# A change to a kernel

A Trainium2 kernel in raw Bass. Each change is traced through the code before it is run; then its result is given, and at the end why.

## The inputs

From the reference program:

~~~python
D_MODEL = 2048
BATCH = 1
SEQ = 256
DEPTH = 1
N_META = 16
RWKV_HEAD = 64
RWKV_HEADS = D_MODEL // RWKV_HEAD
RWKV_DIM = RWKV_HEADS * RWKV_HEAD
DECAY_LORA = 96
ICL_LORA = 96
GATE_LORA = 256
DECAY_SCALE = math.exp(-0.5)
GN_EPS = 64e-5
POOL_WINDOWS = (2, 4, 8, 16)
POOL_GROUPS = len(POOL_WINDOWS)
POOL_DIM = D_MODEL // 2
POOL_GROUP_DIM = POOL_DIM // POOL_GROUPS
N_BRANCHES = 2
RWKV_SPLITS = (RWKV_DIM, RWKV_DIM, RWKV_DIM, DECAY_LORA, ICL_LORA, GATE_LORA)
RWKV_COLS = sum(RWKV_SPLITS)
IN_COLS = RWKV_COLS + POOL_DIM + N_BRANCHES * D_MODEL
PEER_HEADS = 8
PEER_TOPK = 16
N_KEYS = 128
N_EXPERTS = N_KEYS * N_KEYS
PEER_KEY_DIM = 256
PEER_HALF = PEER_KEY_DIM // 2
PEER_BLOCK = 128
DN_ALPHA = (2.0 * DEPTH) ** 0.25
DN_BETA = (8.0 * DEPTH) ** -0.25
LN_EPS = 1e-5
kernel_name = 'hybrid_rwkv7_pool_peer_deepnorm'
_drawn_inputs = setup_inputs
def setup_inputs(seed: int = 0) -> dict:
    key = jax.random.key(seed)
    ks = iter(jax.random.split(key, 40))
    nrm = lambda shape, scale: jax.random.normal(next(ks), shape, jnp.float32) * scale
    uni = lambda shape, lo, hi: jax.random.uniform(next(ks), shape, jnp.float32, lo, hi)
    L, D = DEPTH, D_MODEL
    return {
        'x': nrm((BATCH, SEQ, D), 1.0),
        'meta_tokens': nrm((N_META, D), 1.0),
        'ln_in_g': 1.0 + nrm((D,), 0.05),
        'ln_in_b': nrm((D,), 0.05),
        'w_in': nrm((L, D, IN_COLS), D ** -0.5),
        'mu_shift': uni((L, RWKV_COLS), 0.0, 1.0),
        'w0': uni((L, RWKV_DIM), -4.0, 2.0),
        'w_w2': nrm((L, DECAY_LORA, RWKV_DIM), DECAY_LORA ** -0.5),
        'a0': nrm((L, RWKV_DIM), 0.5),
        'w_a2': nrm((L, ICL_LORA, RWKV_DIM), ICL_LORA ** -0.5),
        'w_g2': nrm((L, GATE_LORA, RWKV_DIM), GATE_LORA ** -0.5),
        'k_k': 0.85 + nrm((L, RWKV_DIM), 0.05),
        'k_a': 1.0 + nrm((L, RWKV_DIM), 0.05),
        'r_k': nrm((L, RWKV_HEADS, RWKV_HEAD), 0.1),
        'gn_g': 1.0 + nrm((L, RWKV_DIM), 0.05),
        'gn_b': nrm((L, RWKV_DIM), 0.05),
        'w_pool': nrm((L, POOL_GROUPS, POOL_GROUP_DIM, POOL_GROUP_DIM), POOL_GROUP_DIM ** -0.5),
        'pool_scale': 1.0 + nrm((L, POOL_DIM), 0.1),
        'b_gate': nrm((L, N_BRANCHES, D), 0.1),
        'w_branch_a': nrm((L, RWKV_DIM, D), RWKV_DIM ** -0.5),
        'w_branch_b': nrm((L, POOL_DIM, D), POOL_DIM ** -0.5),
        'w_out': nrm((L, D, D), DN_BETA * D ** -0.5),
        'ln1_g': 1.0 + nrm((L, D), 0.05),
        'ln1_b': nrm((L, D), 0.05),
        'w_q_peer': nrm((L, D, PEER_HEADS * PEER_KEY_DIM), D ** -0.5),
        'sub_keys': nrm((L, 2, N_KEYS, PEER_HALF), PEER_HALF ** -0.5),
        'u_table': nrm((L, N_EXPERTS, D), D ** -0.5),
        'v_table': nrm((L, N_EXPERTS, D), DN_BETA),
        'ln2_g': 1.0 + nrm((L, D), 0.05),
        'ln2_b': nrm((L, D), 0.05),
    }
def setup_inputs(seed=0):
    import zlib
    import numpy as np
    out = dict(_drawn_inputs(seed))
    spreads = {}
    factors = {}
    for name, (base, spread) in spreads.items():
        noise = np.random.default_rng([zlib.crc32(name.encode()), seed]).standard_normal(out[name].shape)
        drawn = base * np.exp(spread * noise) if base else spread * noise
        out[name] = __import__('jax').numpy.asarray(drawn.astype(out[name].dtype))
    for name, factor in factors.items():
        out[name] = (out[name] * factor).astype(out[name].dtype)
    return out
~~~

## The kernel

This version passes the check below. Parts that the changes do not touch are left out, as marked.

~~~python
import concourse.bass as bass
from concourse import mybir
from contextlib import ExitStack
import numpy as np
F32 = mybir.dt.float32
I32 = mybir.dt.int32
U32 = mybir.dt.uint32
F32R = mybir.dt.float32r
ALU = mybir.AluOpType
ACT = mybir.ActivationFunctionType
AX = mybir.AxisListType
P = 128
D = 2048
KT = D // P
META = 16
SEQ = 256
T = META + SEQ
TT = SEQ // P
HEAD = 64
PAIRS = D // P
CH = 64
NCH = 5
TP = NCH * CH
PAD = TP - T
DECAY_LORA = ICL_LORA = 96
GATE_LORA = 256
DECAY = float(np.exp(-0.5))
# ... lines 28 to 47 left out
HALF = CH // 2
ROW_ALIGN = 512
def constants():
    both = np.zeros((P, NKEPT + NCONST), np.float32)
    kept, c = both[:, :NKEPT], both[:, NKEPT:]
    p, s = np.arange(P)[:, None], np.arange(P)[:, None] % CH
    kept[:, C_ID:C_ID + P] = np.eye(P)
    c[:, C_ONES:C_ONES + P] = p // HEAD == np.arange(P)[None] // HEAD
    c[:, C_SCAN:C_SCAN + TP] = np.arange(TP)[None] % CH != 0
    t = np.arange(CH)[None]
    c[:, C_SU:C_SU + CH] = s < t
    c[:, C_IU:C_IU + CH] = s <= t
    u, q = np.arange(HALF)[None], np.arange(P)[:, None] % HALF
    c[:, C_M1:C_M1 + HALF] = (q % 2 == 0) & (u == q + 1)
    c[:, C_M1 + HALF:C_M1 + CH] = u == q
    c[:, C_IST:C_IST + CH] = s == t
    c[:, C_LEV:C_LEV + CH] = (s // HALF == t // HALF) & (s < t)
    for i in range(1, LEVELS):
        b = 1 << i
        c[:, C_LEV + CH * i:C_LEV + CH * (i + 1)] = (s // b % 2 == 1) & (t // b == s // b - 1)
    c[:, C_CEN:C_CEN + CH] = (s == t) - 1.0 / HEAD
# ... lines 69 to 71 left out
(V_MUR, V_MUK, V_MUV, V_W0, V_A0, V_KK, V_KA, V_RK, V_GNG, V_GNB, V_BG0, V_BG1,
 V_OMR, V_OMK, V_OMV, V_W0H, V_A0H, V_KAH, V_KAC) = range(19)
NRAW, NVEC = 12, 19
class Core:
# ... lines 76 to 91 left out
    def ps(self, name, shape, ctx):
        return ctx.enter_context(self.nc.psum_tensor(name, shape, F32))
    def open_weights(self, w, ctx):
# ... lines 95 to 99 left out
        self.halves = [(W, h, i * D + b * P) for b in range(PAIRS) for i in range(3) for h in range(2)]
# ... lines 101 to 105 left out
    def open_routing(self):
# ... lines 107 to 109 left out
        self.rs = self.over("norm_rs", [P, TT, 4], small + 224)
# ... lines 111 to 123 left out
        self.ef, self.ex = self.over("expert_sides", [P, 2, TOPK], small + 640), self.over("expert_f", [P, TOPK], small + 768)
# ... lines 125 to 164 left out
    def round_half(self, act, g):
        wait(act, self.s_used, g - 2)
        act.wait_ge(self.s_raw[g % 3], 16 * (g // 3) + 16)
        self.nc.scalar.copy(self.w_high[g % 3][:].bitcast(F32R), self.w_raw[g % 3][:]).then_inc(self.s_rounded, 1)
# ... lines 169 to 171 left out
def wait(eng, sem, value):
    if not isinstance(value, int) or value > 0:
        eng.wait_ge(sem, value)
# ... lines 175 to 178 left out
def split(nc, high, low, x):
# ... lines 180 to 185 left out
        mm = nc.tensor.matmul(out, a.bitcast(F32R), b.bitcast(F32R), start=start and n == 0, stop=stop and n == 2)
    return mm
def front_stage(k, w):
    nc = k.nc
    with ExitStack() as ctx:
# ... lines 191 to 195 left out
        stats, mv, rs = sb("ln_stats", [P, 3, 4, 6]), sb("ln_mean_var", [P, 3, 2]), sb("ln_rstd", [P, 3, 2])
# ... lines 197 to 205 left out
        pp = [k.ps(f"lora_project{i}", [P, T], ctx) for i in range(4)]
        s_meta, s_x = k.sem("in_meta"), [k.sem("in_x0"), k.sem("in_x1")]
        s_id, s_gb_raw, s_gb_turn, s_gb = k.sem("in_identity"), k.sem("in_ln_rows"), k.sem("in_ln_turned"), k.sem("in_ln_vectors")
        s_const, s_zero, s_raw, s_pv, s_om = (k.sem(f"in_{n}") for n in ("const", "zero", "raw", "vectors_turned", "one_minus_mu"))
# ... lines 210 to 237 left out
        def _(pool):
# ... lines 239 to 248 left out
            for r in rows:
                done = 0
                while done < r.shape[0]:
                    n = min(r.shape[0] - done, P - at % P)
                    pool.dma_start(raw[at % P:at % P + n, at // P, :], r[done:done + n, :]).then_inc(s_raw, 16)
                    done, at = done + n, at + n
# ... lines 255 to 258 left out
        def _(pe):
# ... lines 260 to 317 left out
            for kt in range(KT):
# ... lines 319 to 321 left out
                mm = product(nc, k.project[0][:, 0:T], (k.w_high[g][:, kh, :], k.w_rest[g][:, kh, :]),
# ... lines 323 to 326 left out
        def _(act):
# ... lines 328 to 336 left out
            def round_lora(g, own=slice(0, POOL0 - LORA0)):
                act.wait_ge(s_w[g], 16)
                return nc.scalar.copy(lhigh[:, QK * g:QK * g + QK, own].bitcast(F32R), lraw[:, QK * g:QK * g + QK, own])
# ... lines 340 to 342 left out
            nc.scalar.activation(scrap, k.h[:, 0, :], ACT.Copy, accum_out=total).then_inc(s_sum, 1)
            act.wait_ge(s_sum, 1)
            nc.scalar.activation(minus_mean, total, ACT.Copy, scale=-1.0 / D).then_inc(s_sum, 1)
            root(0)
            act.wait_ge(s_sum, 2)
            nc.scalar.activation(scrap, k.h[:, 0, :], ACT.Square, bias=minus_mean, accum_out=squares).then_inc(s_squares, 1)
# ... lines 349 to 351 left out
            nc.scalar.activation(shift, minus_mean, ACT.Copy, scale=rs[:, 1, 1:2]).then_inc(s_first_root, 1)
            act.wait_ge(s_first_root, 2)
            for q in range(4):
                x = k.h[:, 0, 512 * q:512 * q + 512]
                nc.scalar.activation(x, x, ACT.Identity, scale=rs[:, 1, 1:2], bias=shift).then_inc(s_first, 1)
                if q == 1:
                    act.wait_ge(s_gb_turn, 1)
                    nc.scalar.copy(gb[:], pv[:, 256:256 + 2 * KT]).then_inc(s_gb, 1)
            root(1)
            act.wait_ge(s_gb, 1)
            for n, (t, q) in enumerate(PIECES):
# ... lines 363 to 371 left out
                for j in range(4):
                    kt = 4 * q + j
                    ins = nc.scalar.activation(turned[t][:, kt, :], tp[(n + 1) % 3][:, j * P:(j + 1) * P], ACT.Identity,
                                               scale=gb[:, kt:kt + 1], bias=gb[:, KT + kt:KT + kt + 1])
# ... lines 376 to 379 left out
            def own(n):
# ... lines 381 to 383 left out
                nc.scalar.activation(k.lora[0:c, i, :], pp[i][0:c, :], ACT.Copy, scale=k.om_lora[0:c, i:i + 1]).then_inc(s_own, 1)
# ... lines 385 to 398 left out
        def _(dve):
# ... lines 400 to 463 left out
            v.tensor_copy(k.vec[:, 0:8, :], pv[:, 0:P].rearrange("p (v r) -> p v r", r=16))
            v.tensor_copy(k.vec[:, 8:NRAW, :], pv[:, P:P + 64].rearrange("p (v r) -> p v r", r=16))
# ... lines 466 to 468 left out
            v.tensor_scalar(k.vec[:, V_OMR:V_OMV + 1, :], k.vec[:, V_MUR:V_MUV + 1, :], -1.0, 1.0, ALU.mult, ALU.add)
            v.tensor_scalar(k.vec[:, V_W0H:V_A0H + 1, :], k.vec[:, V_W0:V_A0 + 1, :], 0.5, None, ALU.mult)
            v.tensor_scalar(k.vec[:, V_KAH, :], k.vec[:, V_KA, :], 0.5, None, ALU.mult)
            v.tensor_scalar(k.vec[:, V_KAC, :], k.vec[:, V_KA, :], -0.5, 1.0, ALU.mult, ALU.add)
            for g in range(3):
                k.rest_half(dve, g)
            def mix(n):
# ... lines 476 to 478 left out
                v.scalar_tensor_tensor(out=k.lora[0:c, i, 1:T], in0=pp[i][0:c, 0:T - 1], scalar=k.mu_lora[0:c, i:i + 1],
                                       in1=k.lora[0:c, i, 1:T], op0=ALU.mult, op1=ALU.add).then_inc(s_mix, 1)
            def residual(g, op, t):
                v.tensor_tensor(k.h[:, t, :], k.h[:, t, :], g, op)
            dve.wait_ge(s_wide, 32)
            dve.wait_ge(s_turn, 1 + 4 * TT)
            residual(gam, ALU.mult, 0)
            mix(0)
            residual(gam, ALU.mult, 1)
            mix(1)
            d()
            residual(bet, ALU.add, 0)
            mix(2)
# ... lines 492 to 516 stand in the diff
CARRIED = (1, 2, 3)
STREAM = ("split", "f", "e")
def schedule(order, units):
    for b in range(-1, PAIRS + 5):
        for name, i, stage in order:
            p = b - stage
            if 0 <= p < (PAIRS + 5 if name in STREAM else PAIRS):
                units[name](i, p, p % 2)
def pool_window(nc, a, scratch, length):
    n, d = nc.vector, nc.vector.drain
    x, size, c0, at = a, 1, 0, 0
    d()
    while size < length:
        y = scratch[at]
        n.tensor_tensor(y[:, c0 + size:T], x[:, c0 + size:T], x[:, c0:T - size], ALU.add)
        d()
        x, c0, size, at = y, c0 + size, 2 * size, 1 - at
    return n.scalar_tensor_tensor(out=a[:, META:], in0=x[:, META:T], scalar=1.0 / length, in1=a[:, META:], op0=ALU.mult, op1=ALU.subtract)
def rwkv_stage(k, w):
    nc = k.nc
    with ExitStack() as ctx:
# ... lines 538 to 544 left out
        sg, am, cs, csm = sb("decay_sigmoid", [P, TP]), sb("rate", [P, TP]), sb("decay_sum", [P, TP]), sb("decay_sum_prev", [P, TP])
        pe_, pi, pm = sb("decay_prod", [P, TP]), sb("decay_prod_inv", [P, TP]), sb("decay_prod_prev", [P, TP])
        kn, sq, rn = sb("k_for_norm", [P, TP]), sb("k_square", [P, TP]), sb("k_rnorm", [P, TP])
        k2, t1, rk = sb("k_mixed", [P, TP]), sb("k_scale", [P, TP]), sb("r_k_prod", [P, TP])
        gate, bon = three("gate", [P, SEQ]), three("bonus", [P, SEQ])
        ast, rst = two("A_st", [P, NCH, CH]), three("R_st", [P, NCH, CH])
        bst, kst, vst = (sb(n, [P, NCH, CH]) for n in ("B_st", "K_st", "V_st"))
        ends = two("chunk_decay", [P, NCH])
        ltd, lto, zs = (sb(n, [P, NCH, CH]) for n in ("LT_diag", "LT_off", "Z_st"))
        xs, yz = sb("X_blocks", [P, NCH, HALF]), sb("Y_LX_blocks", [P, 2, NCH, HALF])
        yb, lx = yz[:, 0], yz[:, 1]
        mt, ys = two("MT_st", [P, NCH, CH]), two("Y_st", [P, NCH, CH])
        rbk, tok = two("RBKT_st", [P, 8, CH]), two("BKV_by_token", [P, 3 * NCH - 2, CH])
        rhs, u, spc, s = sb("rhs", [P, CH]), sb("U", [P, CH]), sb("S_decayed", [P, CH]), two("S", [P, CH])
        yc, ysq, rstd = sb("y", [P, SEQ]), sb("y_square", [P, SEQ]), sb("y_rstd", [P, SEQ])
        pr = k.project
        low = k.ps("low_rank", [P, 512], ctx)
        inv = [k.ps(f"invert{i}", [P, 512], ctx) for i in range(3)]
        ch = [k.ps(f"chain{i}", [P, 512], ctx) for i in range(2)]
        c3 = lambda t, n=CH: t.rearrange("p (c t) -> p c t", t=n)
        names = ("lora_w", "own", "shifted", "lora_mm", "sig", "csum", "exps",
# ... lines 566 to 573 stand in the diff
        turn, center = k.const[:, C_IST:C_IST + CH], k.const[:, C_CEN:C_CEN + CH]
        upper, lower = k.const[:, C_BLK:C_BLK + 1], k.const[:, C_BLK + 1:C_BLK + 2]
        heads = (slice(0, HEAD), slice(HEAD, P))
        real = slice(PAD, TP)
        flat = lambda t: t[:].rearrange("p c t -> p (c t)")[:, real]
        rhs_ps, u_ps, var_ps = ch[0][:, 0:CH], ch[0][:, CH:2 * CH], ch[0][:, 256:512]
        s_ps, y_ps = inv[0][:, TP:TP + CH], ch[1][:, P:P + SEQ]
        def mask(c0, n):
            return k.const[:, c0:c0 + CH].rearrange("p (c t) -> p c t", c=1).to_broadcast((P, n, CH))
        def block_mask(c0, n):
            return k.const[:, c0:c0 + HALF].rearrange("p (c t) -> p c t", c=1).to_broadcast((P, n, HALF))
        def by_head(out, wts, x, start=True, stop=True):
            for h in heads:
                mm = nc.tensor.matmul(out[h], wts[h], x[h], start=start, stop=stop)
            return mm
        def by_token(par, n, c):
            return tok[par][:, n * (NCH - 1) + c, :]
        def chunks(i):
            return range(1 if (1 << i) >= META else 0, NCH)
# ... lines 593 to 595 left out
        def _(sp):
            for b in range(PAIRS):
# ... lines 598 to 603 left out
            for g in range(PAIRS * 6, k.merge_at + GATES + 3):
                k.load_half(sp, g)
        @block.gpsimd
        def _(pool):
            for t in (*ast, bst, kst, vst):
                nc.gpsimd.memset(t[:, 0, 0:PAD], 0.0).then_inc(q["zero"], 1)
            nc.gpsimd.memset(eps[:], GN_EPS).then_inc(q["zero"], 1)
        @block.tensor
        def _(pe):
            at, lead = [KT], [KT]
            def f(n, b, par):
                for _ in range(n):
# ... lines 616 to 627 left out
                    mm = product(nc, pr[tile % 2][:, 0:T - t0], (k.w_high[g % 3][:, kh, :], k.w_rest[g % 3][:, kh, :]),
                                 (k.hT_high[:, kt, t0:T], k.hT[:, kt, t0:T]), kt == 0, kt == KT - 1)
# ... lines 630 to 632 left out
            def lw(_, p, par):
# ... lines 634 to 636 left out
                nc.tensor.matmul(low[:, 0:T], ww2[:], k.lora[0:DECAY_LORA, 0, :], start=True, stop=True).then_inc(q["lora_mm"], 1)
            def la(_, p, par):
                wait(pe, q["sig"], p * 3 + 1)
                nc.tensor.matmul(low[:, 0:T], wa2[:], k.lora[0:ICL_LORA, 1, :], start=True, stop=True).then_inc(q["lora_mm"], 1)
            def lg(_, p, par):
                wait(pe, q["sig"], p * 3 + 2)
                for j in range(2):
                    mm = nc.tensor.matmul(low[:, 0:SEQ], wg2[:, j, :], k.lora[:, 2 + j, META:T], start=(j == 0), stop=(j == 1))
                mm.then_inc(q["lora_mm"], 1)
            def nm(_, p, par):
                wait(pe, q["sig"], p * 3 + 3)
                wait(pe, q["ksq"], p + 1)
                nc.tensor.matmul(low[:, 0:T], ones, sq[:, real], start=True, stop=True).then_inc(q["norm"], 1)
            def bo(_, p, par):
# ... lines 651 to 665 stand in the diff
                for n, lhs in enumerate((bst, kst)):
                    for c in range(1, NCH):
                        m = n * (NCH - 1) + c - 1
                        mm = by_head(inv[1][:, m * CH:(m + 1) * CH], lhs[:, c, :], rst[p % 3][:, c, :])
                mm.then_inc(q["gram2"], 1)
            order = [(n, c) for n in range(3) for c in range(NCH if n == 2 else NCH - 1)]
            def t(j, p, par):
                if j:
                    wait(pe, q["tok"], p * 2 + j)
                else:
                    wait(pe, q["st"], p + 1)
                    wait(pe, q["vst"], p + 1)
                for m, (n, c) in enumerate(order[8 * j:8 * j + 8]):
                    mm = by_head(low[:, m * CH:(m + 1) * CH], (bst, kst, vst)[n][:, c, :], center if n == 2 else turn)
                mm.then_inc(q["tok_mm"], 1)
            def Z(i, p, par):
# ... lines 682 to 687 left out
                if i == LEVELS - 1:
                    wait(pe, q["off"], p + 1)
                for c in chunks(i):
                    mm = by_head(inv[2][:, c * HALF:(c + 1) * HALF], (lto if i == LEVELS - 1 else ltd)[:, c, :], xs[:, c, :])
                mm.then_inc(q["Z"], 1)
            def T_(i, p, par):
                wait(pe, q["Zst"], p * 5 + i)
                wait(pe, q["Y"], p * LEVELS + i)
                if i == 1:
                    wait(pe, q["rbr"], p + 1)
                for c in chunks(i):
                    if i in CARRIED:
                        mm = by_head(inv[1][:, c * CH:(c + 1) * CH], zs[:, c, :], yz[:, :, c, :])
                    else:
                        mm = by_head(inv[1][:, c * HALF:(c + 1) * HALF], zs[:, c, :], yb[:, c, :])
                mm.then_inc(q["WT"], 1)
# ... lines 704 to 709 stand in the diff
                    output(c - 1, p, par)
                if c:
                    wait(pe, q["S"], p * 4 + c)
                    mm = by_head(rhs_ps, ast[par][:, c, :], s[c % 2], start=False)
                mm.then_inc(q["rhs"], 1)
            def output(c, p, par):
                if c == 1:
                    wait(pe, q["Yc"], p)
                y = y_ps[:, (c - 1) * CH:c * CH]
                by_head(y, s[c % 2], rst[p % 3][:, c, :], stop=False)
                by_head(y, by_token(par, 2, c), rbk[par][:, NCH - 2 + c, :], start=False, stop=False)
                by_head(y, u, rbk[par][:, c - 1, :], start=False).then_inc(q["Yo"], 1)
            def u_(c, p, par):
                wait(pe, q["rhsc"], p * 5 + c + 1)
                wait(pe, q["Y"], p * LEVELS + LEVELS)
                by_head(u_ps, ys[par][:, c, :], rhs).then_inc(q["U"], 1)
            def s_(c, p, par):
                wait(pe, q["Uc"], p * 5 + c + 1)
                if c < NCH - 1:
                    if c == 0:
                        wait(pe, q["off"], min(p + 2, PAIRS))
                    by_head(s_ps, by_token(par, 1, c), by_token(par, 2, c), stop=False)
                    by_head(s_ps, by_token(par, 0, c), u, start=False).then_inc(q["Snew"], 1)
                else:
                    output(c, p, par)
            def gv(_, p, par):
                wait(pe, q["sqr"], p + 1)
                nc.tensor.matmul(var_ps, ones, ysq[:], start=True, stop=True).then_inc(q["var"], 1)
            schedule(PE_ORDER, {"f": f, "lw": lw, "la": la, "lg": lg, "nm": nm, "bo": bo, "gr": gr, "rb": rb, "t": t,
                                "Z": Z, "T": T_, "r": r_, "u": u_, "s": s_, "gv": gv})
            f(3 * KT, PAIRS + 5, 0)
        @block.scalar
        def _(act):
            def sp_(u, b, par):
                if 3 <= b * 6 + u < k.merge_at + 2:
                    k.round_half(act, b * 6 + u)
            def e(i, p, par):
                if p >= PAIRS:
                    return
                o = (V_OMR, V_OMK, V_OMV)[i]
                t = (r, kx, v)[i][par]
                if i == 0:
                    wait(act, q["st"], p - 1)
                    wait(act, q["rst"], p - 1)
                wait(act, k.s_used, p * 6 + 2 * i + 2)
                nc.scalar.activation(t[:, real], pr[(3 * p + i) % 2][:, 0:T], ACT.Copy, scale=k.vec[:, o, p:p + 1]).then_inc(q["own"], 1)
            def kn_(_, p, par):
                wait(act, q["shifted"], p * 3 + 3)
                wait(act, q["st"], p)
                nc.scalar.activation(kn[:, real], kx[par][:, real], ACT.Copy, scale=k.vec[:, V_KK, p:p + 1])
            def sq_(_, p, par):
# ... lines 761 to 774 stand in the diff
                nc.scalar.activation(sg[:, real], low[:, 0:T], ACT.Tanh, scale=0.5, bias=k.vec[:, V_W0H, p:p + 1]).then_inc(q["sig"], 1)
                wait(act, q["sig"], p * 3 + 1)
                nc.scalar.activation(sg[:, real], sg[:, real], ACT.Copy, scale=0.5, bias=0.5).then_inc(q["sg"], 1)
            def la(_, p, par):
                wait(act, q["st"], p)
                wait(act, q["lora_mm"], p * 3 + 2)
                nc.scalar.activation(am[:, real], low[:, 0:T], ACT.Tanh, scale=0.5, bias=k.vec[:, V_A0H, p:p + 1]).then_inc(q["sig"], 1)
            def lg(_, p, par):
# ... lines 783 to 793 stand in the diff
                wait(act, q["st"], p)
                wait(act, q["norm"], p + 1)
                nc.scalar.activation(rn[:, real], low[:, 0:T], ACT.Sqrt).then_inc(q["nroot"], 1)
            def ab(_, p, par):
                wait(act, q["shifted"], p * 3 + 3)
                wait(act, q["tok"], p * 2)
                nc.scalar.copy(flat(vst), v[par][:, real]).then_inc(q["vst"], 1)
            def t(j, p, par):
                wait(act, q["tok_mm"], p * 2 + j + 1)
                n = min(8, 3 * NCH - 2 - 8 * j) * CH
                dst = tok[par][:].rearrange("p a b -> p (a b)")[:, 8 * j * CH:8 * j * CH + n]
                nc.scalar.copy(dst, low[:, 0:n]).then_inc(q["tok"], 1)
# ... lines 806 to 814 stand in the diff
            def y(_, p, par):
                wait(act, q["done"], p)
                wait(act, q["Yo"], p * 4 + 4)
                nc.scalar.activation(ysq[:], y_ps, ACT.Square).then_inc(q["sqr"], 1)
                nc.scalar.copy(yc[:], y_ps).then_inc(q["Yc"], 1)
            def lo(_, p, par):
                wait(act, q["Z"], p * 2)
                wait(act, q["maskT"], p + 1)
                nc.scalar.activation(lto[:], c3(inv[0][:, 0:TP]), ACT.Copy, scale=upper).then_inc(q["off"], 1)
            def yf(_, p, par):
                wait(act, q["Y"], p * LEVELS + LEVELS - 1)
                nc.scalar.activation(ys[par][:, :, 0:HALF], yb[:], ACT.Copy, scale=upper)
                nc.scalar.activation(ys[par][:, :, HALF:CH], yb[:], ACT.Copy, scale=lower).then_inc(q["Yfull"], 1)
            def gv(_, p, par):
                wait(act, q["done"], p)
                wait(act, q["var"], p + 1)
                nc.scalar.activation(rstd[:], var_ps, ACT.Sqrt, scale=1.0 / HEAD, bias=eps[:, 0:1]).then_inc(q["vsqrt"], 1)
                if p == PAIRS - 1:
                    k.round_half(act, k.merge_at + 2)
                    k.round_half(act, k.merge_at + 3)
            def ge(_, p, par):
# ... lines 836 to 842 stand in the diff
        @block.vector
        def _(dve):
            d, n = nc.vector.drain, nc.vector
            def rest(u, b, par):
                if 3 <= b * 6 + u < k.merge_at + 2:
                    k.rest_half(dve, b * 6 + u)
            def window(j):
                pool_window(nc, k.pool_in[:, j, :], r, POOL_WINDOWS[j // 2])
            def e(i, p, par):
                tile = 3 * p + i
                if p >= PAIRS:
                    if tile < k.merge_at // 2:
                        dve.wait_ge(k.s_used, 2 * tile + 2)
                        n.tensor_copy(k.pool_in[:, tile - 3 * PAIRS, :], pr[tile % 2][:, 0:T]).then_inc(q["shifted"], 1)
                    if (p - PAIRS, i) in WINDOWS_AT:
                        for j in range(2):
                            window(2 * WINDOWS_AT.index((p - PAIRS, i)) + j)
# ... lines 860 to 863 left out
                n.scalar_tensor_tensor(out=t, in0=pr[tile % 2][:, 0:T - 1], scalar=k.vec[:, m, p:p + 1], in1=t,
                                       op0=ALU.mult, op1=ALU.add).then_inc(q["shifted"], 1)
            def la(_, p, par):
                wait(dve, q["sg"], p + 1)
                n.tensor_tensor_scan(cs[:, real], k.const[:, C_SCAN + PAD:C_SCAN + TP], sg[:, real], 0.0, ALU.mult, ALU.add)
                d()
                n.tensor_tensor(csm[:, real], cs[:, real], sg[:, real], ALU.subtract).then_inc(q["csum"], 1)
            def lk(_, p, par):
                wait(dve, q["rate"], p + 1)
                n.tensor_tensor(k2[:, real], kx[par][:, real], t1[:, real], ALU.mult)
                d()
                n.scalar_tensor_tensor(out=rk[:, CH:TP], in0=r[par][:, CH:TP], scalar=k.vec[:, V_RK, p:p + 1], in1=k2[:, CH:TP],
                                       op0=ALU.mult, op1=ALU.mult).then_inc(q["rk"], 1)
            def nr(_, p, par):
                d()
                wait(dve, q["nroot"], p + 1)
                n.tensor_scalar(rn[:, real], rn[:, real], 1e-12, None, ALU.max)
                d()
                n.reciprocal(rn[:, real], rn[:, real])
            def bo(_, p, par):
                wait(dve, q["bonus"], p + 1)
                n.tensor_tensor(bon[p % 3][:], low[:, 0:SEQ], v[par][:, CH:TP], ALU.mult).then_inc(q["bonr"], 1)
            def ks(_, p, par):
                d()
                wait(dve, q["exps"], p + 1)
                n.tensor_tensor(flat(kst), k2[:, real], pi[:, real], ALU.mult).then_inc(q["kst"], 1)
            def rs(_, p, par):
                wait(dve, q["exps"], p + 1)
                wait(dve, q["Yo"], (p - 1) * 4)
                n.tensor_tensor(rst[p % 3][:, 1:], c3(r[par][:, CH:TP]), c3(pe_[:, CH:TP]), ALU.mult).then_inc(q["rst"], 1)
            def kb(_, p, par):
                d()
                n.tensor_tensor(kn[:, real], kn[:, real], rn[:, real], ALU.mult)
                d()
                n.scalar_tensor_tensor(out=k2[:, real], in0=am[:, real], scalar=1.0, in1=kn[:, real], op0=ALU.add, op1=ALU.mult)
                n.tensor_tensor(flat(ast[par]), kn[:, real], pm[:, real], ALU.mult)
# ... lines 900 to 905 stand in the diff
                wait(dve, q["gram"], p * 2 + 2)
                n.tensor_tensor(mt[par][:], c3(inv[2][:, 0:TP]), mask(C_SU, NCH), ALU.mult).then_inc(q["mtr"], 1)
            def rb(_, p, par):
                wait(dve, q["gram2"], p + 1)
                n.tensor_tensor(rbk[par][:], c3(inv[1][:]), mask(C_IU, 8), ALU.mult).then_inc(q["rbr"], 1)
            def Z(i, p, par):
                if i == 0:
                    d()
                    n.tensor_tensor(yb[:], ltd[:, :, 0:HALF], ltd[:, :, HALF:CH], ALU.add)
                    d()
                    n.tensor_tensor(yb[:], yb[:], block_mask(C_M1, NCH), ALU.mult)
                    d()
                    n.tensor_tensor(yb[:], yb[:], block_mask(C_M1 + HALF, NCH), ALU.add).then_inc(q["Y"], 1)
# ... lines 919 to 921 left out
                wait(dve, q["Z"], p * 2 + (1 if i == 1 else 2))
                n0 = chunks(i).start
                if i == 1:
                    n.transpose(blocks(lx), inv[2][:, 0:NCH * HALF])
                expand(i, c3(inv[2][:, n0 * HALF:NCH * HALF], HALF))
            def expand(i, z):
                c0 = chunks(i).start
                z = z.rearrange("p c (b t) -> p c b t", b=1).to_broadcast((P, NCH - c0, 2, HALF))
                level = k.const[:, C_LEV + CH * i:C_LEV + CH * (i + 1)].rearrange("p (c b t) -> p c b t", c=1, b=2).to_broadcast((P, NCH - c0, 2, HALF))
                n.tensor_tensor(zs[:, c0:].rearrange("p c (b t) -> p c b t", b=2), z, level, ALU.mult).then_inc(q["Zst"], 1)
            def blocks(x, c0=0):
                return x[:, c0:, :].rearrange("p c t -> p (c t)")
            def T_(i, p, par):
                wait(dve, q["WT"], p * 5 + i)
                c0 = chunks(i).start
                if i in CARRIED:
                    both = inv[1][:, 0:TP].rearrange("p (c b t) -> p b c t", b=2, t=HALF)
                    n.tensor_tensor(yz[:], yz[:], both, ALU.add).then_inc(q["Y"], 1)
                    d()
                    n.transpose(blocks(xs), blocks(lx))
                    d()
                    expand(i + 1, xs[:, chunks(i + 1).start:, :])
                    return
                add = c3(inv[1][:, c0 * HALF:NCH * HALF], HALF)
                if i == LEVELS - 1:
                    wait(dve, q["Yfull"], p + 1)
                    y = ys[par][:, c0:, HALF:CH]
                    n.tensor_tensor(y, y, add, ALU.add).then_inc(q["Y"], 1)
                    return
# ... lines 951 to 961 stand in the diff
                        ins = n.scalar_tensor_tensor(out=new, in0=s_ps, scalar=end, in1=spc[:], op0=ALU.mult, op1=ALU.add)
                    else:
                        ins = n.tensor_scalar(new, s_ps, end, None, ALU.mult)
                    ins.then_inc(q["S"], 1)
                    if p == PAIRS - 1 and c in (2, 3):
                        window(c + 2)
            def ge(_, p, par):
                if p == PAIRS - 1:
                    window(6)
                wait(dve, q["vsqrt"], p + 1)
                n.reciprocal(rstd[:], rstd[:])
                if p == PAIRS - 1:
                    k.rest_half(dve, k.merge_at + 2)
            def go(_, p, par):
                d()
                n.scalar_tensor_tensor(out=yc[:], in0=yc[:], scalar=k.vec[:, V_GNG, p:p + 1], in1=rstd[:], op0=ALU.mult, op1=ALU.mult)
                d()
                n.scalar_tensor_tensor(out=yc[:], in0=yc[:], scalar=k.vec[:, V_GNB, p:p + 1], in1=bon[p % 3][:], op0=ALU.add, op1=ALU.add)
                d()
                wait(dve, q["sig"], p * 3 + 3)
                n.tensor_tensor(yc[:], yc[:], gate[p % 3][:], ALU.mult).then_inc(q["y"], 1)
            def gy(_, p, par):
                if p == PAIRS - 1:
                    k.rest_half(dve, k.merge_at + 3)
                wait(dve, q["yhigh"], p + 1)
# ... lines 987 to 993 stand in the diff
    nc.vector.drain()
    nc.vector.bn_aggr(mv, stats)
    nc.vector.drain()
    nc.vector.tensor_scalar(rs[:, 0:1], mv[:, 1:2], LN_EPS, None, ALU.add)
    nc.vector.drain()
    return nc.vector.reciprocal(rs[:, 1:2], rs[:, 0:1])
def norm_refine(nc, rs):
    y, t = rs[:, 2:3], rs[:, 3:4]
    nc.vector.tensor_scalar(t, y, y, rs[:, 0:1], ALU.mult, ALU.mult)
    nc.vector.drain()
# ... lines 1004 to 1015 left out
def merge_stage(k, w):
    nc = k.nc
    groups = len(POOL_WINDOWS)
    with ExitStack() as ctx:
# ... lines 1020 to 1025 left out
        earlier = list(k.sems)
        s_wm, s_mix, s_window = [k.sem(f"pool_wm{g}") for g in range(groups)], k.sem("pool_mixed"), k.sem("pool_window")
        sums = [k.const[:, i * T:(i + 1) * T] for i in range(2)]
# ... lines 1029 to 1050 left out
        def _(pe):
# ... lines 1052 to 1063 left out
            def mix():
                for g in range(groups):
# ... lines 1066 to 1068 left out
                    for j in range(2):
                        for i in range(2):
                            mm = nc.tensor.matmul(mixed(2 * g + j), wm[:, g, i, j * P:(j + 1) * P], k.pool_in[:, 2 * g + i, META:T],
                                                  start=(i == 0), stop=(i == 1))
                        mm.then_inc(s_mix, 1)
            h = (k.hT_high[:, :, META:T], k.hT[:, :, META:T])
# ... lines 1075 to 1094 left out
        def _(act):
            for m in range(KT):
                for j, (n, h) in enumerate(parts):
# ... lines 1098 to 1100 left out
                    if j == 0 and m:
                        act.wait_ge(s_sum, m)
                        nc.scalar.copy(k.mT_high[:, m - 1, :].bitcast(F32R), gt[(m - 1) % 2][:, 0, :]).then_inc(s_high, 1)
                    if n < 2 and h == 1:
                        wait(act, s_done, m - 1)
                        act.wait_ge(k.s_used, g + 1)
                        nc.scalar.activation(gt[m % 2][:, n, :], ps[m % 2][n][:, 0:SEQ], ACT.Sigmoid,
                                             bias=k.vec[:, V_BG0 + n, m:m + 1]).then_inc(s_gate, 1)
                    if m == KT - 1 and (n, h) == (2, 0):
                        act.wait_ge(k.s_used, gates_read)
                        for i in range(2):
                            act.wait_ge(k.s_out_w[i], 16)
                            nc.scalar.copy(out_parts[i][0].bitcast(F32R), k.out_raw[i][:]).then_inc(k.s_out_round, 1)
                    if m == 0 and j == 3:
                        for y in range(2 * groups):
                            act.wait_ge(s_mix, y // 2 * 2 + 2)
                            nc.scalar.activation(k.ybT_high[:, y, :].bitcast(F32R), mixed(y), ACT.Copy,
                                                 scale=k.pool_scale[:, y:y + 1]).then_inc(s_yb_high, 1)
            act.wait_ge(s_sum, KT)
            nc.scalar.copy(k.mT_high[:, KT - 1, :].bitcast(F32R), gt[(KT - 1) % 2][:, 0, :]).then_inc(s_high, 1)
# ... lines 1121 to 1160 left out
def exps(k, act, h, t):
    act.wait_ge(k.s_shift, routed(h, t))
    k.nc.scalar.activation(k.gates[:, t, h, :], k.gates[:, t, h, :], ACT.Exp).then_inc(k.s_exp, 1)
# ... lines 1164 to 1177 left out
def experts(k, h, t, j, side=TOPK):
    v, d, n = k.nc.vector, k.nc.vector.drain, j.stop - j.start
    pf, hot, ef, ex = k.pf[:, :, j], k.hot[:, :, j, 0:side], k.ef[:, :, j], k.ex[:, j]
# ... lines 1181 to 1195 left out
    v.scalar_tensor_tensor(out=ex, in0=ef[:, 0], scalar=float(N_KEYS), in1=ef[:, 1], op0=ALU.mult, op1=ALU.add)
    d()
    return v.tensor_copy(k.idx[:, t, h, j], ex)
# ... lines 1199 to 1241 left out
def route(k, dve, h, t):
    v, d = k.nc.vector, k.nc.vector.drain
    sv, si, sif, cand, tv, ti, pij, pf, hot, ef, ex = k.sv, k.si, k.sif, k.cand, k.tv, k.ti, k.pij, k.pf, k.hot, k.ef, k.ex
# ... lines 1245 to 1266 left out
    v.scalar_tensor_tensor(out=ex[:], in0=ef[:, 0], scalar=float(N_KEYS), in1=ef[:, 1], op0=ALU.mult, op1=ALU.add)
    d()
    v.tensor_copy(k.idx[:, t, h, :], ex[:]).then_inc(k.s_idx, 1)
def out_stage(k, w):
# ... lines 1271 to 1274 left out
    with ExitStack() as ctx:
# ... lines 1276 to 1399 left out
        def scalar(act):
            def rounded(g):
# ... lines 1402 to 1405 left out
                nc.scalar.copy(wh[g % 4].bitcast(F32R), raw[g % 2][:]).then_inc(s_round, 1)
# ... lines 1407 to 1409 left out
            def turned(c):
                act.wait_ge(s_tp, c + 1)
                for j in range(4):
                    kt = 4 * c + j
                    nc.scalar.activation(k.h1T[:, kt, 0:P], tp[(c + 1) % 2][:, j * P:(j + 1) * P], ACT.Copy,
                                         scale=k.h1T[:, kt, P:P + 1]).then_inc(s_tc, 1)
            for g in range(2, QUARTERS):
# ... lines 1417 to 1419 left out
                if g == 8:
                    act.wait_ge(s_key_turn, 1)
                    nc.scalar.copy(k.kT[:], tp[0][:, 0:2 * P].rearrange("p (s c) -> p s c", s=2)).then_inc(s_key, 1)
                    nc.scalar.copy(k.h1T[:, :, GB], tp[0][:, 2 * P:2 * P + 2 * KT].rearrange("p (c k) -> p k c", c=2)).then_inc(s_key, 1)
# ... lines 1424 to 1430 left out
            for i in range(2):
                nc.scalar.copy(k.qT[i][:, 0:P + 2], raw_query[i][:, 0:P + 2]).then_inc(s_q, 1)
            act.wait_ge(s_side_mm, 1)
            nc.scalar.copy(side, tp[0][0:2, 0:2 * P].rearrange("p (s c) -> p s c", s=2)).then_inc(s_side, 1)
            for i in range(2):
                act.wait_ge(s_smm, i + 1)
                nc.scalar.activation(k.sc[:, 0, i, :], score[i], ACT.Copy, scale=k.rs[:, 0, 2:3]).then_inc((k.s_one_side, k.s_s)[i], 1)
# ... lines 1438 to 1478 left out
def route_peer_stage(k, w, out):
# ... lines 1480 to 1489 left out
    with ExitStack() as ctx:
# ... lines 1491 to 1501 left out
        gam, bet, stats, mv, rs = k.gam, k.bet, k.stats, k.mv, k.rs
# ... lines 1503 to 1526 left out
        WRITE = ((0, 1, 2, 3), (2, 3, 0, 1))
# ... lines 1528 to 1678 left out
        def scalar(act):
            def query(h):
                for i in range(2):
                    act.wait_ge(s_qmm, 2 * h + i + 1)
                    act.wait_ge(s_smm, h)
                    nc.scalar.copy(k.qT[i][:], pq[i][:, 0:SEQ]).then_inc(s_q, 1)
            def scores(h, t):
# ... lines 1686 to 1688 left out
                for i in range(2):
                    ins = nc.scalar.copy(k.sc[:, t, i, :], pk[i][:, t * P:(t + 1) * P])
                ins.then_inc(s_s, 1)
            def turned(t):
                for q4 in range(4):
                    act.wait_ge(s_tp, 4 * t + q4 + 1)
                    nc.scalar.copy(k.h1T[:, 4 * q4:4 * q4 + 4, t * P:(t + 1) * P],
# ... lines 1696 to 1700 left out
            def second_tile():
                turned(1)
                gelu(0)
                for i in range(2):
                    act.wait_ge(s_qmm, i + 1)
                    nc.scalar.copy(k.qT[i][:, P:SEQ], pq[i][:, P:SEQ]).then_inc(s_q, 1)
# ... lines 1707 to 1709 left out
            def diagonal(u):
                act.wait_ge(s_weight, u + 1)
                for n in range(UNIT * u, UNIT * (u + 1)):
                    if n >= RD:
                        act.wait_ge(s_added, n - RD + 1)
                    nc.scalar.activation(dg[n % RD], ident, ACT.Copy, scale=weights(n, n + 1)).then_inc(s_diag, 1)
# ... lines 1716 to 1720 left out
            for u in range(UNITS):
# ... lines 1722 to 1740 left out
                if u in WIDE_COPY:
                    i = WIDE_COPY.index(u)
                    for c in range(4):
                        act.wait_ge(s_row, 4 * i + c + 1)
                        nc.scalar.copy((gam, bet)[i][:, quarter(c)], late[c][:]).then_inc(s_wide, 1)
# ... lines 1746 to 1872 left out
def program(nc, w, out):
    ctx = ExitStack()
    with ctx:
# ... lines 1876 to 1883 left out
        k.hT_high = k.sb("hT_high", [P, KT, T], align=ROW_ALIGN)
        with ExitStack() as front:
            k.const = k.sb("constants", [P, NCONST], ctx=front)
            k.vec = k.sb("vectors", [P, NVEC, PAIRS], ctx=front)
# ... lines 1888 to 1890 left out
            k.hT = k.sb("hT", [P, KT, T], ctx=front)
            k.lora = k.sb("lora", [P, 4, T], ctx=front)
# ... lines 1893 to 1897 left out
            k.pool_in = k.sb("pool_in", [P, POOL_DIM // P, T], ctx=front)
# ... lines 1899 to 1909 left out
            k.s_out_round, k.s_out_split, k.s_out_used = (k.sem(f"out_{n}", kept=True) for n in ("rounded", "split", "used"))
# ... lines 1911 to 1953 left out
~~~

## The check

Each version is built for the chip and then run in the instruction-level simulator with its race detector on. The run must end, and the outputs must be finite and agree with the reference within bounds. A version can fail by a data race, a semaphore race, a deadlock, NaN or inf, wrong values, a read of memory that it has not written, or a refusal by the build. The simulator fills memory that was never written with NaN and refuses most reads of bytes that still belong to an earlier tile.

## Change 1, to the kernel above

~~~diff
--- before.py
+++ after.py
@@ -492,25 +492,27 @@
             residual(bet, ALU.add, 1)
             mix(3)
 PE_ORDER = (
-    ("t", 1, 2), ("rb", 0, 2), ("u", 0, 3), ("lw", 0, 1), ("f", 10, 0), ("s", 0, 3), ("Z", 1, 2), ("r", 1, 3), ("la", 0, 1),
-    ("f", 3, 0), ("T", 1, 2), ("u", 1, 3), ("lg", 0, 1), ("f", 3, 0), ("s", 1, 3), ("r", 2, 3), ("T", 2, 2), ("u", 2, 3),
-    ("nm", 0, 1), ("f", 6, 0), ("s", 2, 3), ("r", 3, 3), ("T", 3, 2), ("u", 3, 3), ("f", 8, 0), ("s", 3, 3), ("r", 4, 3),
-    ("T", 4, 2), ("u", 4, 3), ("bo", 0, 1), ("f", 8, 0), ("s", 4, 3), ("Z", 5, 2), ("t", 0, 1), ("gv", 0, 3), ("f", 10, 0),
-    ("T", 5, 2), ("gr", 0, 1), ("r", 0, 2),
+    ("t", 1, 2), ("u", 0, 3), ("Z", 1, 2), ("gv", 0, 4), ("lw", 0, 1), ("f", 10, 0),
+    ("s", 0, 3), ("T", 1, 2), ("r", 1, 3), ("la", 0, 1), ("f", 6, 0),
+    ("u", 1, 3), ("T", 2, 2), ("s", 1, 3), ("r", 2, 3), ("lg", 0, 1), ("f", 10, 0),
+    ("u", 2, 3), ("T", 3, 2), ("s", 2, 3), ("r", 3, 3), ("nm", 0, 1), ("f", 11, 0),
+    ("u", 3, 3), ("T", 4, 2), ("s", 3, 3), ("r", 4, 3), ("bo", 0, 1), ("f", 11, 0),
+    ("u", 4, 3), ("Z", 5, 2), ("gr", 0, 1), ("s", 4, 3), ("T", 5, 2), ("t", 0, 1), ("gr", 1, 1), ("r", 0, 2), ("rb", 0, 1),
 )
 ACT_ORDER = (
-    ("sq", 0, 1), ("ge", 0, 4), ("lg", 0, 1), ("r", 2, 3), ("kn", 0, 1), ("e", 0, 0), ("ex", 0, 1), ("split", 4, 0),
-    ("u", 2, 3), ("nm", 0, 1), ("r", 3, 3), ("u", 3, 3), ("r", 4, 3), ("split", 5, 0), ("split", 0, -1),
-    ("e", 1, 0), ("u", 4, 3), ("yc", 0, 3), ("en", 0, 1), ("yf", 0, 2), ("gv", 0, 3), ("split", 1, -1), ("t", 0, 1), ("t", 1, 1),
-    ("r", 0, 2), ("e", 2, 0), ("u", 0, 2), ("lo", 0, 1), ("split", 2, -1), ("lw", 0, 0), ("la", 0, 0), ("r", 1, 2), ("lt", 0, 0),
-    ("ab", 0, 0), ("split", 3, -1), ("u", 1, 2),
+    ("lo", 0, 2), ("t", 1, 2), ("u", 0, 3), ("e", 2, 1), ("gv", 0, 4), ("lw", 0, 1), ("split", 3, 0), ("ab", 0, 1), ("sq", 0, 1),
+    ("r", 1, 3), ("kn", 0, 1), ("la", 0, 1), ("lt", 0, 1), ("e", 0, 0), ("ge", 0, 4),
+    ("u", 1, 3), ("split", 4, 0), ("r", 2, 3), ("ex", 0, 1), ("lg", 0, 1), ("split", 5, 0),
+    ("u", 2, 3), ("r", 3, 3), ("nm", 0, 1), ("split", 0, -1),
+    ("u", 3, 3), ("r", 4, 3), ("e", 1, 0), ("split", 1, -1), ("yf", 0, 2),
+    ("u", 4, 3), ("split", 2, -1), ("yc", 0, 3), ("t", 0, 1), ("r", 0, 2),
 )
 DVE_ORDER = (
-    ("ge", 0, 4), ("split", 2, 0), ("go", 0, 4), ("s", 0, 3), ("e", 2, 1), ("rb", 0, 2), ("Z", 1, 2), ("la", 0, 1),
-    ("T", 1, 2), ("gy", 0, 4), ("s", 1, 3), ("lk", 0, 1), ("split", 3, 0), ("T", 2, 2), ("s", 2, 3),
-    ("e", 0, 0), ("ks", 0, 1), ("T", 3, 2), ("split", 4, 0), ("s", 3, 3), ("nr", 0, 1), ("T", 4, 2),
-    ("bo", 0, 1), ("kb", 0, 1), ("rs", 0, 1), ("split", 5, 0), ("split", 0, -1), ("e", 1, 0), ("Z", 5, 2),
-    ("split", 1, -1), ("T", 5, 2), ("gr", 0, 1), ("Z", 0, 1), ("gm", 0, 1),
+    ("rb", 0, 2), ("Z", 1, 2), ("split", 2, 0), ("ge", 0, 4), ("e", 2, 1), ("s", 0, 3), ("r", 1, 3), ("T", 1, 2),
+    ("go", 0, 4), ("split", 3, 0), ("la", 0, 1), ("s", 1, 3), ("r", 2, 3), ("T", 2, 2), ("gy", 0, 4), ("lk", 0, 1), ("split", 4, 0), ("e", 0, 0),
+    ("s", 2, 3), ("r", 3, 3), ("T", 3, 2), ("ks", 0, 1), ("split", 5, 0), ("nr", 0, 1),
+    ("s", 3, 3), ("T", 4, 2), ("bo", 0, 1), ("kb", 0, 1), ("rs", 0, 1), ("e", 1, 0), ("split", 0, -1),
+    ("Z", 5, 2), ("gr", 0, 1), ("T", 5, 2), ("Z", 0, 1), ("gm", 0, 1), ("split", 1, -1),
 )
 WINDOWS_AT = ((1, 0), (1, 2))
 GATES = 4
@@ -566,8 +568,7 @@
                  "ksq", "norm", "nroot", "rk", "bonus", "bonr", "st", "kst", "vst", "endc", "gram",
                  "maskT", "off", "mtr", "gram2", "rbr", "tok_mm", "tok", "X", "Y", "Z", "Zst", "WT", "Yfull",
                  "rhs", "rhsc", "U", "Uc", "Snew", "S", "Yo", "Yc", "sqr", "var", "vsqrt",
-                 "done", "zero", "rst", "y", "yhigh", "sg", "rate", "exp1",
-                 "spc")
+                 "done", "zero", "rst", "y", "yhigh", "sg", "rate")
         q = {n: k.sem(f"r_{n}") for n in names}
         n_zero = 6
         ones = k.const[:, C_ONES:C_ONES + P]
@@ -651,15 +652,16 @@
                 wait(pe, q["nroot"], p + 1)
                 wait(pe, q["rk"], p + 1)
                 nc.tensor.matmul(low[:, 0:SEQ], ones, rk[:, CH:TP], start=True, stop=True).then_inc(q["bonus"], 1)
-            def gr(_, p, par):
+            def gr(i, p, par):
                 wait(pe, q["st"], p + 1)
-                wait(pe, q["kst"], p + 1)
-                wait(pe, q["Zst"], p * 5)
-                wait(pe, q["off"], p)
-                for n, lhs in ((0, bst), (2, kst)):
-                    for c in range(NCH):
-                        mm = by_head(inv[n][:, c * CH:(c + 1) * CH], lhs[:, c, :], ast[par][:, c, :])
-                    mm.then_inc(q["gram"], 1)
+                if i:
+                    wait(pe, q["kst"], p + 1)
+                    wait(pe, q["Zst"], p * 5)
+                else:
+                    wait(pe, q["off"], p)
+                for c in range(NCH):
+                    mm = by_head(inv[2 * i][:, c * CH:(c + 1) * CH], (bst, kst)[i][:, c, :], ast[par][:, c, :])
+                mm.then_inc(q["gram"], 1)
             def rb(_, p, par):
                 wait(pe, q["rst"], p + 1)
                 wait(pe, q["Y"], p * LEVELS)
@@ -704,6 +706,7 @@
             def r_(c, p, par):
                 if c == 0:
                     wait(pe, q["tok"], p * 2 + 2)
+                if c == 1:
                     wait(pe, q["vsqrt"], p)
                 mm = by_head(rhs_ps, mt[par][:, c, :], by_token(par, 2, c), stop=(c == 0))
                 if c > 1:
@@ -761,14 +764,6 @@
                 wait(act, q["shifted"], p * 3 + 3)
                 wait(act, q["norm"], p)
                 nc.scalar.activation(sq[:, real], kx[par][:, real], ACT.Square, scale=k.vec[:, V_KK, p:p + 1]).then_inc(q["ksq"], 1)
-            def lt(_, p, par):
-                wait(act, q["sig"], p * 3 + 2)
-                nc.scalar.activation(t1[:, real], am[:, real], ACT.Identity, scale=k.vec[:, V_KAH, p:p + 1],
-                                     bias=k.vec[:, V_KAC, p:p + 1]).then_inc(q["rate"], 1)
-            def en(_, p, par):
-                wait(act, q["S"], (p - 1) * 4)
-                wait(act, q["exp1"], p + 1)
-                nc.scalar.copy(ends[par][:], pe_[:, CH - 1::CH]).then_inc(q["endc"], 1)
             def lw(_, p, par):
                 wait(act, q["csum"], p)
                 wait(act, q["lora_mm"], p * 3 + 1)
@@ -783,11 +778,16 @@
                 wait(act, q["done"], p - 2)
                 wait(act, q["lora_mm"], p * 3 + 3)
                 nc.scalar.copy(gate[p % 3][:], low[:, 0:SEQ]).then_inc(q["sig"], 1)
+            def lt(_, p, par):
+                wait(act, q["rk"], p)
+                wait(act, q["sig"], p * 3 + 2)
+                nc.scalar.activation(t1[:, real], am[:, real], ACT.Identity, scale=k.vec[:, V_KAH, p:p + 1],
+                                     bias=k.vec[:, V_KAC, p:p + 1]).then_inc(q["rate"], 1)
             def ex(_, p, par):
                 wait(act, q["endc"], p)
                 wait(act, q["rst"], p)
                 wait(act, q["csum"], p + 1)
-                nc.scalar.activation(pe_[:, real], cs[:, real], ACT.Exp, scale=-DECAY).then_inc(q["exp1"], 1)
+                nc.scalar.activation(pe_[:, real], cs[:, real], ACT.Exp, scale=-DECAY)
                 nc.scalar.activation(pi[:, real], cs[:, real], ACT.Exp, scale=DECAY)
                 nc.scalar.activation(pm[:, real], csm[:, real], ACT.Exp, scale=-DECAY).then_inc(q["exps"], 1)
             def nm(_, p, par):
@@ -806,9 +806,6 @@
             def r_(c, p, par):
                 wait(act, q["rhs"], p * 5 + c + 1)
                 nc.scalar.copy(rhs[:], rhs_ps).then_inc(q["rhsc"], 1)
-                if 0 < c < NCH - 1:
-                    wait(act, q["S"], p * 4 + c)
-                    nc.scalar.activation(spc[:], s[c % 2][:], ACT.Copy, scale=ends[par][:, c:c + 1]).then_inc(q["spc"], 1)
             def u_(c, p, par):
                 wait(act, q["U"], p * 5 + c + 1)
                 nc.scalar.copy(u[:], u_ps).then_inc(q["Uc"], 1)
@@ -836,7 +833,7 @@
                 wait(act, q["y"], p + 1)
                 nc.scalar.copy(k.ya_high[:, p, :].bitcast(F32R), yc[:]).then_inc(q["yhigh"], 1)
             wait(act, q["zero"], n_zero)
-            schedule(ACT_ORDER, {"split": sp_, "e": e, "kn": kn_, "sq": sq_, "lt": lt, "en": en, "lw": lw, "la": la, "lg": lg, "ex": ex, "nm": nm, "ab": ab, "t": t,
+            schedule(ACT_ORDER, {"split": sp_, "e": e, "kn": kn_, "sq": sq_, "lw": lw, "la": la, "lt": lt, "lg": lg, "ex": ex, "nm": nm, "ab": ab, "t": t,
                                  "r": r_, "u": u_, "yc": y, "gv": gv, "ge": ge, "lo": lo, "yf": yf})
             for g in range(k.merge_at + 4, k.merge_at + GATES + 2):
                 k.round_half(act, g)
@@ -900,6 +897,7 @@
                 d()
                 n.scalar_tensor_tensor(out=flat(bst), in0=k2[:, real], scalar=-0.5, in1=pi[:, real], op0=ALU.mult, op1=ALU.mult).then_inc(q["st"], 1)
             def gr(_, p, par):
+                n.tensor_copy(ends[par][:], pe_[:, CH - 1::CH]).then_inc(q["endc"], 1)
                 wait(dve, q["gram"], p * 2 + 1)
                 n.tensor_tensor(ltd[:], c3(inv[0][:, 0:TP]), mask(C_LEV, NCH), ALU.mult).then_inc(q["maskT"], 1)
             def gm(_, p, par):
@@ -951,11 +949,13 @@
                 n.tensor_tensor(yb[:, c0:], yb[:, c0:], add, ALU.add).then_inc(q["Y"], 1)
                 d()
                 n.transpose(blocks(xs, c0), blocks(yb, c0)).then_inc(q["X"], 1)
+            def r_(c, p, par):
+                if 0 < c < NCH - 1:
+                    d()
+                    n.tensor_scalar(spc[:], s[c % 2][:], ends[par][:, c:c + 1], None, ALU.mult)
             def s_(c, p, par):
                 if c < NCH - 1:
-                    wait(dve, q["endc"], p + 1)
-                    if c:
-                        wait(dve, q["spc"], p * 3 + c)
+                    d()
                     wait(dve, q["Snew"], p * 4 + c + 1)
                     end, new = ends[par][:, c:c + 1], s[(c + 1) % 2][:]
                     if c:
@@ -987,7 +987,7 @@
                 rest_bits(n, k.ya_rest[:, p, :], yc[:], k.ya_high[:, p, :]).then_inc(q["done"], 1)
             wait(dve, q["zero"], n_zero)
             schedule(DVE_ORDER, {"split": rest, "e": e, "la": la, "lk": lk, "nr": nr, "bo": bo, "ks": ks, "rs": rs, "kb": kb,
-                                 "gr": gr, "gm": gm, "rb": rb, "Z": Z, "T": T_, "s": s_, "ge": ge, "go": go, "gy": gy})
+                                 "gr": gr, "gm": gm, "rb": rb, "Z": Z, "T": T_, "r": r_, "s": s_, "ge": ge, "go": go, "gy": gy})
             for g in range(k.merge_at + 4, k.merge_at + GATES + 1):
                 k.rest_half(dve, g)
 def norm_variance(nc, stats, mv, rs):
~~~

### Trace

1. The hunks in order.
- PE, ACT and DVE orders are rewritten. A unit (name, i, stage) runs pair p = b − stage in trip b.
- Semaphores `exp1` and `spc` are dropped.
- PE `gr` splits into i=0 (`inv[0]`, waits `off`) and i=1 (`inv[2]`, waits `kst`, `Zst`).
- PE `r_`: the `vsqrt >= p` wait moves from c == 0 to c == 1. It touches `ch[0]`.
- ACT `en` is removed. `lt` gains `rk >= p`. The first Exp loses its increment. The `spc` write leaves ACT `r_`.
- DVE `gr` writes `ends`. New DVE `r_` writes `spc`. `s_` trades its `endc` and `spc` waits for `d()`.

2. Bank `ch[0]` is [128, 512] fp32, one 2 KiB bank. It holds `rhs_ps` (0:64), `u_ps` (64:128) and `var_ps` (256:512). The Trainium skill, page "PSUM — Partial Sum Buffer", states that two engines on one bank and quadrant collide even at disjoint columns.
PE order on this bank for trip b: u0(b−3), gv(b−4), r1(b−3), u1, r2, …, u4, then r0(b−2) near the end.
ACT order: u0 copy(b−3), gv sqrt(b−4), r1 copy(b−3), …, r0 copy(b−2) last.

3. Is the ACT sqrt ordered against later PE writes? ACT gv(p−1) reads `var_ps` and increments `vsqrt` to p. The next PE write of the bank is r1(p), which now waits `vsqrt >= p`. For p=1 in trip 4, gv(0) gives 1 and the wait is 1. For p=15 in trip 18, gv(14) gives 15. The diff puts the wait before the `by_head(rhs_ps, ...)` line, so the moved wait covers it.
The r0(p) write comes in trip p+2 after u4(p−1), which waited `rhsc`, so ACT's earlier reads there are complete.

4. The other direction: PE gv writes `var_ps` right after u0. Take trip 4. PE issues t1(2), u0(1), Z1(2), gv(0).
- u0(1): `by_head(u_ps, ys[par][:, c, :], rhs).then_inc(q["U"], 1)` brings `U` to 6.
- ACT u0(1): `wait(act, q["U"], p * 5 + c + 1)` = 6, then `nc.scalar.copy(u[:], u_ps).then_inc(q["Uc"], 1)` brings `Uc` to 6. It reads all 128 partitions of `ch[0]`.
- PE gv(0): `wait(pe, q["sqr"], p + 1)` = 1, then a matmul into `var_ps` on all 128 partitions.
Does anything hold gv(0) until `Uc` reaches 6?

5. The wait on `sqr`. ACT yc(0) has stage 3 and runs late in trip 3, so `sqr` = 1 is met before trip 4 starts. It says nothing about ACT's trip-4 u0 copy.
The waits of the PE units before gv in trip 4:
- t1(2) waits `tok >= 5`. ACT t0(2) produces it in trip 3.
- u0(1) waits `rhsc >= 6`, from the ACT r0(1) copy, the last unit of trip 3. It also waits `Y >= 12`, from DVE T5(1) in trip 3.
- Z1(2): its first waits are in lines 682 to 687, which are left out. The printed `off` wait applies only to the last level.
The first `Uc` wait is in s0(1), `wait(pe, q["Uc"], p * 5 + c + 1)` = 6, and that comes after gv, lw and f.

6. Could the unseen waits of Z1 close the gap through another engine? Z1 stands second in DVE's trip, `("rb", 0, 2), ("Z", 1, 2)`, and DVE Z1 waits `Z` from PE Z1. So PE Z1(2) can wait on DVE work only up to rb(2) or the start of Z1. DVE rb(2) waits `gram2` from PE rb(2) in trip 3, which precedes u0(1). No DVE unit before that point follows ACT's u0 copy of trip 4.
A direct `Uc` wait inside Z would belong to a different data chain (`ltd`, `xs`), and no printed line shows one.
In the passing order gv sat after s4, whose `Uc >= p*5+5` wait cleared every ACT read of `u_ps`. That guard is lost by the move. The PE write to `var_ps` and the ACT read of `u_ps` are unordered in one bank on all four quadrants. This begins in trip 4 and repeats through p=15.
Both are released by u0 finishing, with only ten small Z1 matmuls between them on PE, so they can overlap in time.

7. The start flag of gv clears the written bits of `ch[0]`. Is a group open? The r0 group stops in the previous trip, u0 is single per head, and r1 opens with start afterwards. No sum is lost.

8. `ends` on DVE. gr(p) reads `pe_[:, CH - 1::CH]`, columns 63 to 319, all inside `real` = 48:320. ks(p) and rs(p) come earlier in the same trip and wait `exps >= p+1`, on the third of ACT's in-order activations.
ACT ex(p+1) waits `endc >= p+1` before overwriting `pe_`.
`ends[par]` was last read by s3(p−2), earlier in the same trip, with kb's drains between. Readers r1 and s0 of pair p come two trips later behind `d()`.

9. `spc` on DVE. The order is s0, r1, T1, …, s1. r_(c) drains and then reads `s[c % 2]`, which s(c−1) wrote. s_(c) drains and then reads `spc`. r(c+1) drains before rewriting it. The operands are SBUF with a [P,1] scalar, which is legal on DVE.

10. `lt` waits `rk >= p`. lk(p−1) reads `t1` in its first instruction and increments `rk` on its last, after a drain. The overwrite of `t1` is ordered.

11. `gram` counts. gr0 gives 2p+1 and gr1 gives 2p+2, matching DVE gr and gm.
- gr0(p) waits `off >= p`, from ACT lo(p−1), the first ACT unit of the same trip.
- `s_ps` shares `inv[0]`. s3(b−3) is read by DVE s3, and PE r4 waits `S >= p*4+4` before gr0.
- s0(p) waits `off >= p+2`, which is lo(p+1) at the head of the same trip.
- gr1(p) waits `Zst >= 5p`, which DVE Z5(p−1) supplies before it.

12. Bank `low`. t0(p) follows `st`, which DVE kb raises after bo has read `low`. lw(p) follows t1(p−1), and its waits are in lines 634 to 636, which are left out.
`inv[1]`: rb(p) waits `Y >= 6p`, from DVE T5(p−1), and T1 waits `rbr`.

13. Is there a cycle? In trip b: PE Z5 → DVE Z5 → PE gr0 → DVE gr → DVE T5 (needs PE T5, which needs `Zst` from Z5 and follows s4, which needs the ACT u4 copy) → PE t0 (`vst` comes early) → gr1 → DVE gm. Then r0 waits `tok >= 2p+2` from ACT t1 at the head of the trip.
ACT lo waits `Z >= 2p` and `maskT`, both from the previous trip. ACT e2 needs `s_used`, and DVE e2 follows ge, which needs ACT gv, which follows ACT e2.
The f counts sum to 10+6+10+11+11 = 48 = 3·KT, the same total as before. No cycle shows in the printed lines. The weight waits inside f are left out.

14. Weighing. The printed code leaves PE gv(p−1) writing `ch[0]` unordered with ACT u0(p) reading it, from trip 4 on. That lack of ordering holds on every schedule. A deadlock through unseen weight waits remains possible but nothing printed shows one. The forecast is a PSUM bank conflict reported as a data race.

Verdict before the run: it fails with a data race (chance of passing: 24 in 100).

### Result

The version failed with a data race.

~~~text
PsumBankConflict: PSUM bank conflict (core 0): Activation READ(chain0) and the earlier PE WRITE(chain0) both use PSUM bank 6, partitions 0-31, and nothing orders them: the earlier instruction is PE instruction #1256 and engine Activation is only synchronized with PE instructions through #1245.
Prior Instruction I-2057 :  PE Matmult wait:S[r_sqr]>=1 out=[dt.float32@chain0_set+256:[[512, 128], [1, 256]]] in=[dt.float32@y_square_set:[[256, 128], [1, 256]], dt.float32@constants_set:[[1154, 128], [1, 128]]] start_tensor_calc=True stop_tensor_calc=True tile_size=(128, 128) tile_position=(0, 0)  update:S[r_var]++1
Current Instruction I-8241 : ACT TensorCopy wait:S[r_U]>=6 out=[dt.float32@U_set:[[64, 128], [1, 64]]] in=[dt.float32@chain0_set+64:[[512, 128], [1, 64]]]  update:S[r_Uc]++1
~~~

## Trying a fix

Steps 4 to 6 found it: the message's PE Matmult, waiting `r_sqr>=1`, is gv(0), and its ACT TensorCopy, waiting `r_U>=6`, is u0(1), on bank 6. PE gv must wait for `Uc >= 5(p+1)+1`, capped at `PAIRS * 5` because the last gv has no following u0.

~~~diff
--- before.py
+++ after.py
@@ -738,4 +738,5 @@
             def gv(_, p, par):
                 wait(pe, q["sqr"], p + 1)
+                wait(pe, q["Uc"], min((p + 1) * 5 + 1, PAIRS * 5))
                 nc.tensor.matmul(var_ps, ones, ysq[:], start=True, stop=True).then_inc(q["var"], 1)
             schedule(PE_ORDER, {"f": f, "lw": lw, "la": la, "lg": lg, "nm": nm, "bo": bo, "gr": gr, "rb": rb, "t": t,
~~~

For gv(0) the new wait is 6, the count that the ACT copy raises, and for gv(15) it is 80, the final count. ACT reaches u0 after lo and t1, neither of which needs PE work after gv, so no cycle is added. The moved `vsqrt` wait already protects the later square root read. The remaining risk is a second conflict in the new orders, hidden so far or resting on left-out waits. Chance of passing: 83 in 100.

The patched version passed the check.

The run confirms the cause and clears the forecast's worry about a second conflict; the patched version was not run on a chip. The patch cures the fault: the ACT copy that must finish is the one that raises `Uc`. It holds gv, and the PE work queued behind gv, until that copy is done. For pair 15 it orders nothing new, since s4(15) already waited for 80. No other printed place shows the slip.

## Why change 1 failed

By the Trainium skill, "PSUM — Partial Sum Buffer", two engines on one bank and quadrant collide even at disjoint columns. Before the change, gv stood after s4, whose `Uc` wait had cleared the last ACT read of `u_ps`. By that page a chip would raise a collision error and could read wrong `u` if the two overlap (not run).

The trace in hindsight. The forecast was right. Steps 4 to 6 decided it: they found the reported pair and the guard lost when gv left its place after s4.

Two steps hold in their conclusion but not in their reasons. Step 3 credits u4's `rhsc` wait with clearing ACT's reads before r0(p), but that wait covers ACT only through the r4 copy of `rhs_ps`. The u4 copy of `u_ps` is covered by the `Uc` wait of s4(p−1), which also precedes r0(p).

Step 13 draws DVE Z5 → PE gr0 and DVE T5 → PE t0, which are not printed waits: gr0 waits `st` and `off`, and t0 waits `st` and `vst`. It is gr1 and PE T5 that wait on the `Zst` of DVE Z5.

Steps 5 and 6 rested on the left-out waits of PE `Z`; the message shows that they do not order the pair. Steps 12 and 13 left the `lw` and weight waits unseen. The patched version adds only the `Uc` wait and passed, so neither hides a race or deadlock in the simulator.

To carry over. When a reorder moves a matmul whose output shares a PSUM bank with another region, check that every other engine's read or write of that bank in the same quadrants is ordered with it, either by a wait reached before its new position or because that access waits for the matmul; its old neighbour's wait may have been the only guard.
